# Operand placement offsets for the mix, hidden and low-weight buffers, load order in the hand-scheduled opening, and the entry to the down projection

A Trainium2 kernel in Tile, reviewed for correctness before it was run.

## The reference

~~~python
import jax, jax.numpy as jnp
from jax import lax
import numpy as np
D_MODEL = 2048
BATCH = 1
SEQ = 256
DEPTH = 1
N_META = 16
CHUNK = 128
MIX_DIM = D_MODEL
N_RET_HEADS = 8
RET_HEAD_DIM = 128
RET_DIM = N_RET_HEADS * RET_HEAD_DIM
N_FOX_HEADS = 8
FOX_HEAD_DIM = 128
FOX_DIM = N_FOX_HEADS * FOX_HEAD_DIM
IN_DIM = 4 * RET_DIM + 3 * FOX_DIM + N_FOX_HEADS
D_FF = 5632
CONV_WIDTH = 3
ROPE_BASE = 10000.0
NORM_EPS = 1e-6
kernel_name = "hymba_retention_fox_convffn_block"
def _rmsnorm(x, gain):
    x32 = x.astype(jnp.float32)
    y = x32 * lax.rsqrt(jnp.mean(x32 * x32, axis=-1, keepdims=True) + NORM_EPS)
    return (y * gain.astype(jnp.float32)).astype(x.dtype)
def _heads(t, n_heads):
    b, l, _ = t.shape
    return t.reshape(b, l, n_heads, -1).transpose(0, 2, 1, 3)
def _rotary(t, pos):
    d = t.shape[-1]
    inv_freq = 1.0 / (ROPE_BASE ** (jnp.arange(0, d, 2, dtype=jnp.float32) / d))
    ang = pos[:, None] * inv_freq[None, :]
    cos, sin = jnp.cos(ang), jnp.sin(ang)
    t1, t2 = t[..., : d // 2], t[..., d // 2:]
    return jnp.concatenate([t1 * cos - t2 * sin, t1 * sin + t2 * cos], axis=-1)
def _decay_matrix(log_g, n):
    idx = jnp.arange(n, dtype=jnp.float32)
    diff = idx[:, None] - idx[None, :]
    return jnp.where(diff >= 0, jnp.exp(jnp.maximum(diff, 0.0)[None] * log_g[:, None, None]), 0.0)
def _ret_intra(q, k, v, dmat):
    s = jnp.einsum('bhid,bhjd->bhij', q, k) * dmat[None]
    return jnp.einsum('bhij,bhjv->bhiv', s, v)
def _retention(q, k, v, log_g):
    b, h, l, dv = v.shape
    m = N_META
    out_m = _ret_intra(q[:, :, :m], k[:, :, :m], v[:, :, :m], _decay_matrix(log_g, m))
    zeta_m = jnp.exp((m - 1 - jnp.arange(m, dtype=jnp.float32))[None, :] * log_g[:, None])
    state0 = jnp.einsum('bhjd,bhjv,hj->bhdv', k[:, :, :m], v[:, :, :m], zeta_m)
    n_chunks = (l - m) // CHUNK
    def to_chunks(t):
        return t[:, :, m:].reshape(b, h, n_chunks, CHUNK, t.shape[-1]).transpose(2, 0, 1, 3, 4)
    pos_c = jnp.arange(CHUNK, dtype=jnp.float32)
    d_c = _decay_matrix(log_g, CHUNK)
    xi = jnp.exp((pos_c + 1.0)[None, :] * log_g[:, None])
    zeta = jnp.exp((CHUNK - 1.0 - pos_c)[None, :] * log_g[:, None])
    g_chunk = jnp.exp(CHUNK * log_g)[None, :, None, None]
    def step(state, qkv):
        qc, kc, vc = qkv
        o = _ret_intra(qc, kc, vc, d_c) + jnp.einsum('bhid,bhdv,hi->bhiv', qc, state, xi)
        state = g_chunk * state + jnp.einsum('bhjd,bhjv,hj->bhdv', kc, vc, zeta)
        return state, o
    _, o = lax.scan(step, state0, (to_chunks(q), to_chunks(k), to_chunks(v)))
    o = o.transpose(1, 2, 0, 3, 4).reshape(b, h, n_chunks * CHUNK, dv)
    return jnp.concatenate([out_m, o], axis=2)
def _forgetting_attention(q, k, v, log_f):
    l = q.shape[2]
    scale = q.shape[-1] ** -0.5
    cum = jnp.cumsum(log_f, axis=-1)
    bounds = [0, N_META] + [N_META + CHUNK * (i + 1) for i in range((l - N_META) // CHUNK)]
    outs = []
    for s, e in zip(bounds[:-1], bounds[1:]):
        logits = jnp.einsum('bhqd,bhkd->bhqk', q[:, :, s:e], k[:, :, :e]).astype(jnp.float32) * scale
        logits = logits + cum[:, :, s:e, None] - cum[:, :, None, :e]
        causal = jnp.arange(s, e)[:, None] >= jnp.arange(e)[None, :]
        p = jax.nn.softmax(jnp.where(causal[None, None], logits, -jnp.inf), axis=-1)
        outs.append(jnp.einsum('bhqk,bhkd->bhqd', p.astype(v.dtype), v[:, :, :e]))
    return jnp.concatenate(outs, axis=2)
def _head_groupnorm(o, gain):
    mu = jnp.mean(o, axis=-1, keepdims=True)
    var = jnp.mean(jnp.square(o - mu), axis=-1, keepdims=True)
    y = (o - mu) * lax.rsqrt(var + NORM_EPS)
    b, h, l, d = o.shape
    return y.transpose(0, 2, 1, 3).reshape(b, l, h * d) * gain.astype(jnp.float32)
def _causal_dwconv(u, w, bias):
    kw = w.shape[0]
    l = u.shape[1]
    up = jnp.pad(u, ((0, 0), (kw - 1, 0), (0, 0)))
    y = bias
    for i in range(kw):
        y = y + w[i] * up[:, i:i + l]
    return y
def setup_inputs(seed: int = 0) -> dict:
    key = jax.random.key(seed)
    ks = jax.random.split(key, 16)
    f32 = jnp.float32
    x = jax.random.normal(ks[0], (BATCH, SEQ, D_MODEL), f32)
    meta_tokens = jax.random.normal(ks[1], (N_META, D_MODEL), f32)
    norm1_gain = 1.0 + 0.01 * jax.random.normal(ks[2], (DEPTH, D_MODEL), f32)
    w_in = jax.random.normal(ks[3], (DEPTH, D_MODEL, IN_DIM), f32) * D_MODEL ** -0.5
    b_forget = (jnp.linspace(1.0, 5.0, N_FOX_HEADS, dtype=f32)[None, :]
                + 0.1 * jax.random.normal(ks[4], (DEPTH, N_FOX_HEADS), f32))
    ret_norm_gain = 1.0 + 0.01 * jax.random.normal(ks[5], (DEPTH, RET_DIM), f32)
    w_out = jax.random.normal(ks[6], (DEPTH, MIX_DIM, D_MODEL), f32) * MIX_DIM ** -0.5
    norm2_gain = 1.0 + 0.01 * jax.random.normal(ks[7], (DEPTH, D_MODEL), f32)
    w_up = jax.random.normal(ks[8], (DEPTH, D_MODEL, 2 * D_FF), f32) * D_MODEL ** -0.5
    conv_w = jax.random.normal(ks[9], (DEPTH, CONV_WIDTH, 2 * D_FF), f32) * CONV_WIDTH ** -0.5
    conv_b = 0.01 * jax.random.normal(ks[10], (DEPTH, 2 * D_FF), f32)
    w_down = jax.random.normal(ks[11], (DEPTH, D_FF, D_MODEL), f32) * D_FF ** -0.5
    final_norm_gain = 1.0 + 0.01 * jax.random.normal(ks[12], (D_MODEL,), f32)
    return {"x": x, "meta_tokens": meta_tokens, "norm1_gain": norm1_gain, "w_in": w_in,
            "b_forget": b_forget, "ret_norm_gain": ret_norm_gain, "w_out": w_out,
            "norm2_gain": norm2_gain, "w_up": w_up, "conv_w": conv_w, "conv_b": conv_b,
            "w_down": w_down, "final_norm_gain": final_norm_gain}
def reference(x, meta_tokens, norm1_gain, w_in, b_forget, ret_norm_gain, w_out,
              norm2_gain, w_up, conv_w, conv_b, w_down, final_norm_gain):
    b = x.shape[0]
    f32 = jnp.float32
    h = jnp.concatenate([jnp.broadcast_to(meta_tokens[None].astype(x.dtype), (b, N_META, D_MODEL)), x], axis=1)
    l = h.shape[1]
    pos = jnp.arange(l, dtype=f32)
    log_g = jnp.log1p(-jnp.exp2(-5.0 - jnp.arange(N_RET_HEADS, dtype=f32)))
    split_at = np.cumsum([RET_DIM] * 4 + [FOX_DIM] * 3)[:].tolist()
    for layer in range(DEPTH):
        a = _rmsnorm(h, norm1_gain[layer])
        proj = a @ w_in[layer]
        r_q, r_k, r_v, r_g, f_q, f_k, f_v, f_f = jnp.split(proj, split_at, axis=-1)
        rq = _rotary(_heads(r_q, N_RET_HEADS).astype(f32), pos)
        rk = _rotary(_heads(r_k, N_RET_HEADS).astype(f32), pos) * RET_HEAD_DIM ** -0.5
        rv = _heads(r_v, N_RET_HEADS).astype(f32)
        ret = _head_groupnorm(_retention(rq, rk, rv, log_g), ret_norm_gain[layer])
        ret = (jax.nn.silu(r_g.astype(f32)) * ret).astype(x.dtype)
        log_f = jax.nn.log_sigmoid(f_f.astype(f32) + b_forget[layer].astype(f32)).transpose(0, 2, 1)
        fox = _forgetting_attention(_heads(f_q, N_FOX_HEADS), _heads(f_k, N_FOX_HEADS),
                                    _heads(f_v, N_FOX_HEADS), log_f)
        fox = fox.transpose(0, 2, 1, 3).reshape(b, l, FOX_DIM).astype(x.dtype)
        h = h + jnp.concatenate([ret, fox], axis=-1) @ w_out[layer]
        c = _rmsnorm(h, norm2_gain[layer])
        u = _causal_dwconv(c @ w_up[layer], conv_w[layer], conv_b[layer])
        gate, val = jnp.split(u, 2, axis=-1)
        h = h + (jax.nn.silu(gate) * val) @ w_down[layer]
    out = _rmsnorm(h, final_norm_gain)
    return out[:, N_META:]
_first_inputs = setup_inputs
def setup_inputs(seed=0):
    import zlib
    import numpy as np
    out = dict(_first_inputs(seed))
    spreads = {}
    factors = {'norm1_gain': 5.872,
     'ret_norm_gain': 8.0,
     'norm2_gain': 8.0,
     'conv_b': 8.0,
     'final_norm_gain': 5.809}
    for name, (base, spread) in spreads.items():
        noise = np.random.default_rng([zlib.crc32(name.encode()), seed]).standard_normal(out[name].shape)
        drawn = base * np.exp(spread * noise) if base else spread * noise
        out[name] = __import__('jax').numpy.asarray(drawn.astype(out[name].dtype))
    for name, factor in factors.items():
        out[name] = (out[name] * factor).astype(out[name].dtype)
    return out
_narrow_inputs = setup_inputs
def setup_inputs(seed=0):
    out = dict(_narrow_inputs(seed))
    wider = {'ret_norm_gain': 4.65, 'norm2_gain': 5.07, 'conv_b': 5.13, 'final_norm_gain': 6.54}
    for name, times in wider.items():
        mean = out[name].mean()
        out[name] = (mean + times * (out[name] - mean)).astype(out[name].dtype)
    return out
_drawn_inputs = setup_inputs
def setup_inputs(seed=0):
    import zlib
    import numpy as np
    out = dict(_drawn_inputs(seed))
    spreads = {}
    factors = {}
    for name, (base, spread) in spreads.items():
        noise = np.random.default_rng([zlib.crc32(name.encode()), seed]).standard_normal(out[name].shape)
        drawn = base * np.exp(spread * noise) if base else spread * noise
        out[name] = __import__('jax').numpy.asarray(drawn.astype(out[name].dtype))
    for name, factor in factors.items():
        out[name] = (out[name] * factor).astype(out[name].dtype)
    return out
~~~

## The kernel before

This version passed the check below.

~~~python
from contextlib import ExitStack
import concourse.bass as bass
import concourse.tile as tile
from concourse import mybir
from concourse._compat import with_exitstack
from concourse.masks import make_identity
F32 = mybir.dt.float32
F32R = mybir.dt.float32r
AF = mybir.ActivationFunctionType
ALU = mybir.AluOpType
AX = mybir.AxisListType
P = 128
D = 2048
KT = D // P
META = 16
SEQ = 256
L = META + SEQ
Q0 = META - 2
NQ = L - Q0
NH = 8
FF = 5632
FT = FF // P
QT = 86
CH = 8
GPAD = 48
ROW = 576
HROW = 320
XOFF = 304
MOFF = 4
HOFF = 44
EPS = 1e-6
HSCALE = P ** -0.5
BIG = 3.0e38
WARM = 8
RT = ((0, P), (P, P), (2 * P, L - 2 * P))
XT = ((0, Q0 + QT), (Q0 + QT, QT), (Q0 + 2 * QT, QT))
@with_exitstack
def block(ctx: ExitStack, tc: tile.TileContext, xT_d, vec_d, wf_d, bf_d, trig_d, decay_d, mask_d,
          win_d, wout_d, wup_d, wdown_d, out_d):
    nc = tc.nc
    const = ctx.enter_context(tc.tile_pool(name="const", bufs=1))
    act = ctx.enter_context(tc.tile_pool(name="act", bufs=1))
    small = ctx.enter_context(tc.tile_pool(name="small", bufs=1))
    wp = ctx.enter_context(tc.tile_pool(name="wp", bufs=4))
    ps = ctx.enter_context(tc.tile_pool(name="ps", bufs=4, space=bass.MemoryType.PSUM))
    pa = ctx.enter_context(tc.tile_pool(name="pa", bufs=4, space=bass.MemoryType.PSUM))
    vec = const.tile([P, 40 + 352 + 8], F32, name="vec")[:, :40 + 352]
    xT = act.tile([P, KT, L + 1], F32, name="xT")
    g2, gf, rgn = vec[:, 0:16], vec[:, 16:32], vec[:, 32:40]
    cw = vec[:, 40:40 + 264].rearrange("p (w n) -> p w n", w=3)
    cb = vec[:, 40 + 264:]
    ident = const.tile([P, P], F32, name="ident")
    make_identity(nc, ident)
    ones = const.tile([P, P], F32, name="ones")
    nc.vector.memset(ones, 1.0)
    mean = const.tile([P, P], F32R, name="mean")
    nc.vector.tensor_scalar(out=mean, in0=ones, scalar1=1.0 / P, scalar2=None, op0=ALU.mult)
    eps = const.tile([P, 1], F32, name="eps")
    nc.vector.memset(eps, EPS)
    warm = pa.tile([P, 512], F32, tag="pa", name="warm")
    for _ in range(WARM):
        nc.tensor.matmul(warm[:, :P], ones, ones, start=True, stop=True)
    def split_weights(src, nk=CH):
        raw = wp.tile([P, CH, P], F32, tag="raw", name="raw", bufs=4)
        hi = wp.tile([P, CH, P], F32R, tag="hi", name="hi")
        lo = wp.tile([P, CH, P], F32R, tag="lo", name="lo")
        nc.sync.dma_start(raw[:, :nk], src)
        nc.scalar.copy(out=hi[:, :nk], in_=raw[:, :nk])
        nc.vector.tensor_tensor(out=lo[:, :nk], in0=raw[:, :nk], in1=hi[:, :nk].bitcast(F32),
                                op=ALU.subtract)
        return hi, lo
    def product(out, w, x, start, stop):
        (wh, wl), (xh, xl) = w, x
        nc.tensor.matmul(out, wh, xh, start=start, stop=False)
        nc.tensor.matmul(out, wh, xl, start=False, stop=False)
        nc.tensor.matmul(out, wl, xh, start=False, stop=stop)
    def project(out, src, xh, xl, chunks=((0, CH), (CH, CH)), start=True, stop=True, ahead=None):
        for i, (c, nk) in enumerate(chunks):
            hi, lo = split_weights(src[:, c:c + nk], nk)
            if i == 0 and ahead is not None:
                nc.tensor.matmul(ahead[0], hi[:, 0], ahead[1], start=True, stop=True)
            for k in range(nk):
                product(out, (hi[:, k], lo[:, k]), (xh[:, c + k], xl[:, c + k]),
                        start and i == 0 and k == 0, stop and i == len(chunks) - 1 and k == nk - 1)
    def rsqrt(out, src, scale, v, tmp):
        nc.scalar.activation(out=out, in_=src, func=AF.Sqrt, bias=eps[:src.shape[0]], scale=scale)
        nc.vector.tensor_scalar(out=v, in0=src, scalar1=scale, scalar2=EPS, op0=ALU.mult, op1=ALU.add)
        nc.vector.reciprocal(out=out, in_=out)
        nc.vector.tensor_tensor(out=tmp, in0=out, in1=out, op=ALU.mult)
        nc.vector.scalar_tensor_tensor(out=tmp, in0=v, scalar=-0.5, in1=tmp, op0=ALU.mult, op1=ALU.mult)
        nc.vector.scalar_tensor_tensor(out=out, in0=tmp, scalar=1.5, in1=out, op0=ALU.add, op1=ALU.mult)
    def rms_rows(parts, n, w, between=None):
        nt = n // w
        pc = pa.tile([P, 512], F32, tag="pa", name="pc")
        for t in range(nt):
            for j, part in enumerate(parts):
                nc.tensor.matmul(pc[:w, t:t + 1], part[:, t * w:(t + 1) * w], ones[:, 0:1],
                                 start=j == 0, stop=j == len(parts) - 1)
        v, r, tmp = (small.tile([P, 4], F32, tag=f"rms{j}", name=f"rms{j}")[:w, :nt] for j in range(3))
        rsqrt(r, pc[:w, :nt], 1.0 / D, v, tmp)
        if between is not None:
            between()
        pr = pa.tile([P, 512], F32, tag="pa", name="pr")
        for t in range(nt):
            nc.tensor.transpose(out=pr[:, t * w:(t + 1) * w], in_=r[:, t:t + 1].broadcast_to([w, P]),
                                identity=ident[:w, :w])
        return pr[:, :n]
    late = ctx.enter_context(tc.tile_pool(name="late", bufs=2))
    mixes = ExitStack()
    mp = mixes.enter_context(tc.tile_pool(name="mp", bufs=1))
    rows = [mp.tile([P, KT, ROW], F32R, name=n) for n in ("hirows", "lorows")]
    xh, xl = (r[:, :, XOFF:XOFF + L] for r in rows)
    mixh, mixl = (r[:, :, MOFF:MOFF + NQ] for r in rows)
    with ExitStack() as early:
        ap = early.enter_context(tc.tile_pool(name="ap", bufs=1))
        at = early.enter_context(tc.tile_pool(name="at", bufs=2))
        wf = ap.tile([P, KT, NH], F32, name="wf")
        wfs = ap.tile([P, KT, 32 + NH], F32R, name="wfs")
        bf = ap.tile([NH, 1], F32, name="bf")
        rot = ap.tile([P, 2, L], F32, name="rot")
        r1 = ap.tile([P, L], F32, name="r1")
        r1s = ap.tile([P, L], F32, name="r1s")
        mask = ap.tile([P, 3, L], F32, name="mask")
        nc.gpsimd.memset(wfs[:, :, NH:32].bitcast(F32), 0.0)
        heads = [ps.tile([P, 512], F32, tag="ps", name=n) for n in ("first", "second", "third", "fourth")]
        first, second, third, fourth = heads
        sources = [(win_d[m], n0) for m, n0 in ((32, Q0), (40, 0), (48, 0), (33, Q0))]
        pf = pa.tile([P, 512], F32, tag="pa", name="pf")
        squares = ap.tile([P, NH, L], F32, tag="heads", name="squares")
        ss = squares[:, :4]
        pieces = [(j, c, nk) for c, nk in ((0, 4), (4, 4), (CH, CH)) for j in range(3)] + [(3, 0, CH), (3, CH, CH)]
        raws, his, los = {}, {}, {}
        def load_x(k, w, engine=nc.sync):
            engine.dma_start(xT[:, k:k + w], xT_d[:, k:k + w])
        def load_w(i):
            j, c, nk = pieces[i]
            raws[i] = wp.tile([P, CH, P], F32, tag="raw", name="raw", bufs=4)
            nc.sync.dma_start(raws[i][:, :nk], sources[j][0][:, c:c + nk])
        def split_w(i):
            nk = pieces[i][2]
            his[i] = wp.tile([P, CH, P], F32R, tag="hi", name="hi")
            los[i] = wp.tile([P, CH, P], F32R, tag="lo", name="lo")
            nc.scalar.copy(out=his[i][:, :nk], in_=raws[i][:, :nk])
            nc.vector.tensor_tensor(out=los[i][:, :nk], in0=raws[i][:, :nk], in1=his[i][:, :nk].bitcast(F32),
                                    op=ALU.subtract)
        def split_x(k, n):
            for k in range(k, k + n):
                gain = xT[:, k, L:L + 1]
                nc.scalar.activation(out=xh[:, k], in_=xT[:, k, :L], func=AF.Copy, scale=gain)
                nc.vector.scalar_tensor_tensor(out=xl[:, k], in0=xT[:, k, :L], scalar=gain,
                                               in1=xh[:, k].bitcast(F32), op0=ALU.mult, op1=ALU.subtract)
        def gates(k, n):
            for k in range(k, k + n):
                for m in ((k - 1, k) if k == KT - 1 else (k - 1,) if k else ()):
                    nc.tensor.matmul(pf[:NH, :L], wfs[:, m, :NH], xl[:, m], start=False, stop=False)
                nc.tensor.matmul(pf[:32 + NH, :L], wfs[:, k], xh[:, k], start=k == 0, stop=k == KT - 1)
        def tops(i, k=0, n=None):
            j, c, nk = pieces[i]
            n0 = sources[j][1]
            out = heads[j][:, :L - n0]
            for k in range(k, k + (n or nk)):
                nc.tensor.matmul(out, his[i][:, k], xh[:, c + k, n0:], start=c + k == 0, stop=False)
                nc.tensor.matmul(out, his[i][:, k], xl[:, c + k, n0:], start=False, stop=False)
        def rests(i):
            j, c, nk = pieces[i]
            n0 = sources[j][1]
            for k in range(nk):
                nc.tensor.matmul(heads[j][:, :L - n0], los[i][:, k], xh[:, c + k, n0:], start=False,
                                 stop=c + k == KT - 1)
        def square(out, k, n):
            nc.scalar.activation(out=out, in_=xT[:, k:k + n, :L], func=AF.Square)
        def add(out, a, b):
            nc.vector.tensor_tensor(out=out, in0=a, in1=b, op=ALU.add)
        with tc.manual_schedule():
            load_x(0, 1, nc.scalar)
            load_x(1, 1, nc.scalar)
            nc.sync.dma_start(wf, wf_d)
            load_w(0)
            load_x(2, 2)
            load_w(1)
            load_w(2)
            load_x(4, 4)
            load_w(3)
            load_x(8, 4)
            load_x(12, 4)
            nc.scalar.copy(out=wfs[:, :, :NH], in_=wf)
            nc.vector.tensor_tensor(out=wfs[:, :, 32:], in0=wf, in1=wfs[:, :, :NH].bitcast(F32), op=ALU.subtract)
            split_x(0, 2)
            gates(0, 2)
            split_w(0)
            tops(0, 0, 2)
            split_x(2, 2)
            gates(2, 2)
            tops(0, 2, 2)
            split_w(1)
            load_w(4)
            tops(1)
            rests(0)
            split_w(2)
            load_w(5)
            tops(2)
            rests(1)
            split_x(4, 4)
            gates(4, 4)
            split_w(3)
            load_w(6)
            tops(3)
            rests(2)
            square(squares, 0, CH)
            split_w(4)
            load_w(7)
            tops(4)
            rests(3)
            split_w(5)
            load_w(8)
            tops(5)
            rests(4)
            split_x(8, 8)
            gates(8, 8)
            split_w(6)
            load_w(9)
            tops(6)
            rests(5)
            add(ss, ss, squares[:, 4:])
            halves = [ap.tile([P, 4, L], F32, tag="big", name="sq", bufs=2) for _ in range(2)]
            square(halves[0], 8, 4)
            split_w(7)
            load_w(10)
            tops(7)
            rests(6)
            square(halves[1], 12, 4)
            add(ss, ss, halves[0])
            add(ss, ss, halves[1])
            add(ss[:, :2], ss[:, :2], ss[:, 2:])
            sst = late.tile([P, L], F32, tag="s2", name="sst")
            add(sst, ss[:, 0], ss[:, 1])
            split_w(8)
            tops(8)
            split_w(9)
            pr = rms_rows([sst], L, 68, between=lambda: (rests(7), rests(8), tops(9)))
            nc.scalar.copy(out=r1, in_=pr)
            nc.vector.tensor_scalar(out=r1s, in0=r1, scalar1=HSCALE, scalar2=None, op0=ALU.mult)
            split_w(10)
            rests(9)
            tops(10)
            rests(10)
        tc.keep_in_program_order(nc.sync.dma_start(rot, trig_d))
        nc.sync.dma_start(bf, bf_d)
        tc.keep_in_program_order(nc.sync.dma_start(mask, mask_d))
        tc.keep_in_program_order(nc.sync.dma_start(vec, vec_d))
        zl = late.tile([NH, L], F32, tag="t", name="zl")
        nc.scalar.copy(out=zl, in_=pf[32:32 + NH, :L])
        z = late.tile([NH, L], F32, tag="t", name="z")
        nc.vector.tensor_tensor(out=z, in0=pf[:NH, :L], in1=zl, op=ALU.add)
        nc.vector.tensor_tensor(out=z, in0=z, in1=r1[:NH], op=ALU.mult)
        nc.vector.tensor_scalar(out=z, in0=z, scalar1=bf, scalar2=None, op0=ALU.add)
        e = late.tile([NH, L], F32, tag="t", name="e")
        u = late.tile([NH, L], F32, tag="c", name="u", bufs=3)
        lnu = late.tile([NH, L], F32, tag="c", name="lnu", bufs=3)
        um = late.tile([NH, L], F32, tag="c", name="um", bufs=3)
        ncum = late.tile([NH, L], F32, tag="s2", name="ncum")
        nc.vector.tensor_scalar(out=um, in0=z, scalar1=-1.0, scalar2=None, op0=ALU.mult)
        nc.vector.tensor_tensor(out=e, in0=z, in1=um, op=ALU.min)
        nc.scalar.activation(out=e, in_=e, func=AF.Exp)
        nc.vector.tensor_scalar(out=u, in0=e, scalar1=1.0, scalar2=None, op0=ALU.add)
        nc.scalar.activation(out=lnu, in_=u, func=AF.Ln)
        nc.vector.tensor_scalar(out=um, in0=u, scalar1=-1.0, scalar2=None, op0=ALU.add)
        nc.vector.tensor_tensor(out=e, in0=e, in1=um, op=ALU.subtract)
        nc.vector.reciprocal(out=u, in_=u)
        nc.vector.tensor_tensor(out=e, in0=e, in1=u, op=ALU.mult)
        nc.vector.tensor_tensor(out=lnu, in0=lnu, in1=e, op=ALU.add)
        nc.vector.tensor_scalar(out=z, in0=z, scalar1=-1.0, scalar2=0.0, op0=ALU.mult, op1=ALU.max)
        nc.vector.tensor_tensor(out=lnu, in0=lnu, in1=z, op=ALU.add)
        nc.vector.tensor_tensor_scan(out=ncum, data0=ones[:NH, 0:1].broadcast_to([NH, L]), data1=lnu,
                                     initial=0.0, op0=ALU.mult, op1=ALU.add)
        cumj = ap.tile([P, NH, L], F32, tag="heads", name="cumj")
        for h in range(0, NH, 4):
            row = ap.tile([1, 4, L], F32, tag="big", name="row", bufs=2)
            nc.sync.dma_start(row, ncum[h:h + 4])
            nc.gpsimd.partition_broadcast(cumj[:, h:h + 4].rearrange("p h t -> p (h t)"),
                                          row.rearrange("p h t -> p (h t)"))
        pc = pa.tile([P, 512], F32, tag="pa", name="pc")
        for t in range(3):
            nc.tensor.transpose(out=pc[:QT, t * NH:(t + 1) * NH],
                                in_=ncum[:, Q0 + t * QT:Q0 + (t + 1) * QT], identity=ident[:NH, :NH])
        cumi = ap.tile([QT, 3, NH], F32, name="cumi")
        nc.vector.tensor_copy(cumi, pc[:QT, :3 * NH].rearrange("p (t h) -> p t h", h=NH))
        def fox_head(h, given=()):
            acc = list(given) + [ps.tile([P, 512], F32, tag="ps", name=f"fox{h}_{j}") for j in range(len(given), 3)]
            for a, base, n0 in list(zip(acc, (32, 40, 48), (Q0, 0, 0)))[len(given):]:
                project(a[:, :L - n0], win_d[base + h], xh[:, :, n0:], xl[:, :, n0:])
            qT = at.tile([P, NQ], F32, tag="qT", name="qT")
            nc.vector.tensor_tensor(out=qT, in0=acc[0][:, :NQ], in1=r1s[:, Q0:], op=ALU.mult)
            kT = at.tile([P, L], F32, tag="kT", name="kT")
            nc.vector.tensor_tensor(out=kT, in0=acc[1][:, :L], in1=r1, op=ALU.mult)
            vT = at.tile([P, L], F32, tag="vT", name="vT")
            nc.vector.tensor_tensor(out=vT, in0=acc[2][:, :L], in1=r1, op=ALU.mult)
            probs = []
            for t in range(3):
                n = Q0 + (t + 1) * QT
                nm = at.tile([QT, L], F32, tag="nm", name="nm", bufs=3)
                nc.vector.scalar_tensor_tensor(out=nm[:, :n], in0=cumj[:QT, h, :n],
                                               scalar=cumi[:, t, h:h + 1], in1=mask[:QT, t, :n],
                                               op0=ALU.subtract, op1=ALU.add)
                pl = pa.tile([P, 512], F32, tag="pa", name="pl")
                nc.tensor.matmul(pl[:QT, :n], qT[:, t * QT:(t + 1) * QT], kT[:, :n], start=True, stop=True)
                nl = at.tile([QT, L], F32, tag="nl", name="nl", bufs=3)
                nmax = at.tile([QT, 1], F32, tag="nmax", name="nmax", bufs=3)
                nc.vector.tensor_tensor_reduce(out=nl[:, :n], in0=pl[:QT, :n], in1=nm[:, :n], scale=-1.0,
                                               scalar=BIG, op0=ALU.add, op1=ALU.min, accum_out=nmax)
                pt = at.tile([QT, L], F32, tag="pt", name="pt", bufs=3)
                den = at.tile([QT, 1], F32, tag="den", name="den", bufs=3)
                nc.scalar.activation(out=pt[:, :n], in_=nl[:, :n], func=AF.Exp, bias=nmax, scale=-1.0,
                                     accum_out=den)
                nc.vector.reciprocal(out=den, in_=den)
                nc.vector.tensor_scalar(out=pt[:, :n], in0=pt[:, :n], scalar1=den, scalar2=None, op0=ALU.mult)
                probs.append(pt)
            v = at.tile([P, 3, P], F32, tag="v", name="v")
            pv = pa.tile([P, 512], F32, tag="pa", name="pv")
            for j, (j0, jw) in enumerate(XT):
                nc.tensor.transpose(out=pv[:jw, j * P:(j + 1) * P], in_=vT[:, j0:j0 + jw], identity=ident)
            nc.scalar.copy(out=v[:XT[0][1], 0], in_=pv[:XT[0][1], :P])
            nc.scalar.copy(out=v[:QT, 1:], in_=pv[:QT, P:3 * P].rearrange("p (j d) -> p j d", d=P))
            probT = at.tile([XT[0][1], 3, NQ], F32, tag="probT", name="probT", bufs=1)
            for t in range(3):
                cols = slice(t * QT, (t + 1) * QT)
                pp = pa.tile([P, 512], F32, tag="pa", name="pp")
                for j, (j0, jw) in enumerate(XT[:t + 1]):
                    nc.tensor.transpose(out=pp[:jw, j * QT:(j + 1) * QT], in_=probs[t][:, j0:j0 + jw],
                                        identity=ident[:QT, :QT])
                nc.scalar.copy(out=probT[:, 0, cols], in_=pp[:XT[0][1], :QT])
                if t:
                    nc.scalar.copy(out=probT[:QT, 1:t + 1, cols],
                                   in_=pp[:QT, QT:(t + 1) * QT].rearrange("p (j i) -> p j i", i=QT))
            po = pa.tile([P, 512], F32, tag="pa", name="po")
            for j, (j0, jw) in enumerate(XT):
                i0 = j * QT
                nc.tensor.matmul(po[:, i0:NQ], v[:jw, j], probT[:jw, j, i0:], start=j == 0, stop=j == 2)
            nc.scalar.copy(out=mixh[:, NH + h], in_=po[:, :NQ])
            nc.vector.tensor_tensor(out=mixl[:, NH + h], in0=po[:, :NQ], in1=mixh[:, NH + h].bitcast(F32),
                                    op=ALU.subtract)
        def rotary(out, src, n0):
            half = P // 2
            n = L - n0
            nc.vector.tensor_tensor(out=out, in0=src, in1=rot[:, 0, n0:], op=ALU.mult)
            sw = at.tile([P, L], F32, tag="nm", name="sw", bufs=3)
            for a, b in ((0, half), (half, 0)):
                nc.vector.tensor_tensor(out=sw[a:a + half, :n], in0=src[b:b + half], in1=rot[b:b + half, 1, n0:],
                                        op=ALU.mult)
            nc.vector.tensor_tensor(out=out, in0=out, in1=sw[:, :n], op=ALU.add)
        def ret_head(h):
            acc = [ps.tile([P, 512], F32, tag="ps", name=f"ret{h}_{j}") for j in range(3)]
            for a, base, n0 in zip(acc, (0, 8, 16), (Q0, 0, 0)):
                project(a[:, :L - n0], win_d[base + h], xh[:, :, n0:], xl[:, :, n0:])
            qT = at.tile([P, NQ], F32, tag="qT", name="qT")
            rotary(qT, acc[0][:, :NQ], Q0)
            kT = at.tile([P, L], F32, tag="kT", name="kT")
            rotary(kT, acc[1][:, :L], 0)
            vT = at.tile([P, L], F32, tag="vT", name="vT")
            nc.vector.tensor_tensor(out=vT, in0=acc[2][:, :L], in1=r1, op=ALU.mult)
            v = at.tile([P, 3, P], F32, tag="v", name="v")
            vsum = at.tile([P, 3], F32, tag="vsum", name="vsum")
            pv = pa.tile([P, 512], F32, tag="pa", name="pv")
            for j, (j0, jw) in enumerate(RT):
                nc.tensor.transpose(out=pv[:jw, j * P:(j + 1) * P], in_=vT[:, j0:j0 + jw], identity=ident)
            pv3 = pv[:, :3 * P].rearrange("p (j d) -> p j d", d=P)
            for js, jw in ((slice(0, 2), P), (slice(2, 3), RT[2][1])):
                nc.vector.tensor_reduce(out=vsum[:jw, js], in_=pv3[:jw, js], axis=AX.X, op=ALU.add, negate=True)
            for j, (j0, jw) in enumerate(RT):
                nc.scalar.activation(out=v[:jw, j], in_=pv3[:jw, j], func=AF.Identity, bias=vsum[:jw, j:j + 1],
                                     scale=float(P))
            s = at.tile([P, 3, NQ], F32, tag="s", name="s", bufs=1)
            po = pa.tile([P, 512], F32, tag="pa", name="po")
            for j, (j0, jw) in enumerate(RT):
                i0 = max(j0 - Q0, 0)
                u0 = max(Q0 - j0, 0)
                pst = pa.tile([P, 512], F32, tag="pa", name="pst")
                nc.tensor.matmul(pst[:jw, :NQ - i0], kT[:, j0:j0 + jw], qT[:, i0:], start=True, stop=True)
                nc.vector.tensor_tensor(out=s[:jw, j, i0:], in0=pst[:jw, :NQ - i0],
                                        in1=decay[:jw, h, u0:u0 + NQ - i0], op=ALU.mult)
            for j, (j0, jw) in enumerate(RT):
                i0 = max(j0 - Q0, 0)
                nc.tensor.matmul(po[:, i0:NQ], v[:jw, j], s[:jw, j, i0:], start=j == 0, stop=j == 2)
            o2 = at.tile([P, NQ], F32, tag="nm", name="o2", bufs=3)
            nc.scalar.activation(out=o2, in_=po[:, :NQ], func=AF.Square)
            o2h = at.tile([P, NQ], F32R, tag="o2h", name="o2h", bufs=1)
            o2l = at.tile([P, NQ], F32R, tag="o2l", name="o2l", bufs=1)
            nc.scalar.copy(out=o2h, in_=o2)
            nc.vector.tensor_tensor(out=o2l, in0=o2, in1=o2h.bitcast(F32), op=ALU.subtract)
            pvar = pa.tile([P, 512], F32, tag="pa", name="pvar")
            nc.tensor.matmul(pvar[:, :NQ], mean, o2h, start=True, stop=False)
            nc.tensor.matmul(pvar[:, :NQ], mean, o2l, start=False, stop=True)
            rr = at.tile([P, NQ], F32, tag="pt", name="rr", bufs=3)
            rsqrt(rr, pvar[:, :NQ], 1.0, o2, at.tile([P, NQ], F32, tag="nl", name="rt", bufs=3))
            nc.vector.scalar_tensor_tensor(out=rr, in0=po[:, :NQ], scalar=rgn[:, h:h + 1], in1=rr,
                                           op0=ALU.mult, op1=ALU.mult)
            return rr
        def ret_gate(h, rr):
            acc = ps.tile([P, 512], F32, tag="ps", name=f"ret{h}_g")
            project(acc[:, :NQ], win_d[24 + h], xh[:, :, Q0:], xl[:, :, Q0:])
            gT = at.tile([P, NQ], F32, tag="nl", name="gT", bufs=3)
            nc.vector.tensor_tensor(out=gT, in0=acc[:, :NQ], in1=r1[:, Q0:], op=ALU.mult)
            nc.scalar.activation(out=gT, in_=gT, func=AF.Silu)
            nc.vector.tensor_tensor(out=rr, in0=rr, in1=gT, op=ALU.mult)
            nc.scalar.copy(out=mixh[:, h], in_=rr)
            nc.vector.tensor_tensor(out=mixl[:, h], in0=rr, in1=mixh[:, h].bitcast(F32), op=ALU.subtract)
        for h in range(NH):
            fox_head(h, ((first, second, third), (fourth,))[h] if h < 2 else ())
        decay = ap.tile([P, NH, L], F32, tag="heads", name="decay")
        nc.sync.dma_start(decay, decay_d)
        for j in range(2):
            nc.vector.tensor_tensor(out=rot[:, j], in0=rot[:, j], in1=r1, op=ALU.mult)
        normed = None
        for h in range(NH):
            held, normed = normed, ret_head(h)
            if held is not None:
                ret_gate(h - 1, held)
        ret_gate(NH - 1, normed)
    up = ctx.enter_context(tc.tile_pool(name="up", bufs=1, side="right"))
    hh, hl = (up.tile([P, KT, HROW], F32R, name=n)[:, :, HOFF:HOFF + NQ] for n in ("hh", "hl"))
    ss2 = late.tile([P, NQ], F32, name="ss2", bufs=1)
    for n in range(KT):
        acc = ps.tile([P, 512], F32, tag="ps", name="acc_o")
        project(acc[:, :NQ], wout_d[n], mixh, mixl, ((CH, CH), (0, CH)))
        hn = xT[:, n, Q0:L]
        nc.vector.tensor_tensor(out=hn, in0=acc[:, :NQ], in1=hn, op=ALU.add)
        nc.scalar.activation(out=hh[:, n], in_=hn, func=AF.Copy, scale=g2[:, n:n + 1])
        nc.vector.scalar_tensor_tensor(out=hl[:, n], in0=hn, scalar=g2[:, n:n + 1],
                                       in1=hh[:, n].bitcast(F32), op0=ALU.mult, op1=ALU.subtract)
        if n == 0:
            nc.scalar.activation(out=ss2, in_=hn, func=AF.Square)
        else:
            s2 = late.tile([P, NQ], F32, tag="s2", name="s2")
            nc.scalar.activation(out=s2, in_=hn, func=AF.Square)
            nc.gpsimd.tensor_tensor(out=ss2, in0=ss2, in1=s2, op=ALU.add)
    r2 = late.tile([P, NQ], F32, name="r2", bufs=1)
    nc.scalar.copy(out=r2, in_=rms_rows([ss2], NQ, QT))
    mixes.close()
    gp = ctx.enter_context(tc.tile_pool(name="gp", bufs=1))
    gs = gp.tile([P, GPAD + 2 * FT * SEQ], F32R, name="gs")
    gh, gl = gs[:, GPAD:].rearrange("p (j k t) -> j p k t", j=2, t=SEQ)
    def conv(acc, n):
        t = late.tile([P, NQ], F32, tag="t", name="t")
        nc.vector.tensor_tensor(out=t, in0=acc[:, :NQ], in1=r2, op=ALU.mult)
        c = late.tile([P, SEQ], F32, tag="c", name="c", bufs=3)
        nc.scalar.activation(out=c, in_=t[:, 2:], func=AF.Identity, bias=cb[:, n:n + 1], scale=cw[:, 2, n:n + 1])
        for w in (1, 0):
            nc.vector.scalar_tensor_tensor(out=c, in0=t[:, w:w + SEQ], scalar=cw[:, w, n:n + 1], in1=c,
                                           op0=ALU.mult, op1=ALU.add)
        return c
    for n in range(FT):
        pair = []
        for m in (n, FT + n):
            acc = ps.tile([P, 512], F32, tag="ps", name="acc_u")
            project(acc[:, :NQ], wup_d[m], hh, hl)
            c = conv(acc, m)
            if m == n:
                nc.scalar.activation(out=c, in_=c, func=AF.Silu)
            pair.append(c)
        g, val = pair
        nc.vector.tensor_tensor(out=g, in0=g, in1=val, op=ALU.mult)
        nc.scalar.copy(out=gh[:, n], in_=g)
        nc.vector.tensor_tensor(out=gl[:, n], in0=g, in1=gh[:, n].bitcast(F32), op=ALU.subtract)
    seed = gp.tile([P, 1], F32, name="seed")
    ss3 = gp.tile([P, SEQ], F32, name="ss3")
    y = xT
    for n in range(KT):
        acc = ps.tile([P, 512], F32, tag="ps", name="acc_d")
        project(acc[:, :SEQ], wdown_d[n], gh, gl, [(c, min(CH, FT - c)) for c in range(0, FT, CH)],
                ahead=(acc, gh[:, :2]) if n == 0 else None)
        yn = y[:, n, META:L]
        nc.vector.tensor_tensor(out=yn, in0=acc[:, :SEQ], in1=yn, op=ALU.add)
        if n == 0:
            nc.scalar.activation(out=ss3, in_=yn, func=AF.Square)
            tc.keep_in_program_order(nc.scalar.activation(out=seed, in_=eps, func=AF.Sqrt))
        else:
            s3 = late.tile([P, SEQ], F32, tag="s2", name="s3")
            nc.scalar.activation(out=s3, in_=yn, func=AF.Square)
            if n < KT - 1:
                nc.gpsimd.tensor_tensor(out=ss3, in0=ss3, in1=s3, op=ALU.add)
        nc.gpsimd.tensor_scalar(out=yn, in0=yn, scalar1=gf[:, n:n + 1], scalar2=None, op0=ALU.mult)
    pr = rms_rows([ss3, s3], SEQ, P)
    n = 0
    for w in (1, 1, 2, 2, 2, 2, 2, 2, 2):
        yn = y[:, n:n + w, META:L]
        nc.vector.tensor_tensor(out=yn, in0=yn, in1=pr[:, None, :].broadcast_to([P, w, SEQ]), op=ALU.mult)
        nc.sync.dma_start(out_d[:, n:n + w], yn)
        n += w
def constants():
    import numpy as np
    f = np.float32
    half = P // 2
    inv = (f(1.0) / np.power(f(10000.0), np.arange(0, P, 2, dtype=f) / f(P))).astype(f)
    ang = inv[:, None] * np.arange(L, dtype=f)[None]
    trig = np.empty((P, 2, L), f)
    trig[:half, 0] = trig[half:, 0] = np.cos(ang)
    trig[:half, 1] = np.sin(ang)
    trig[half:, 1] = -np.sin(ang)
    u = np.arange(L)[None] - np.arange(P)[:, None]
    log_g = np.log1p(-np.exp2(-5.0 - np.arange(NH)))
    decay = np.where(u[:, None] >= 0, np.exp(np.maximum(u, 0)[:, None] * log_g[None, :, None]) * (HSCALE / P), 0.0)
    i = Q0 + np.arange(P)[:, None] + QT * np.arange(3)[None]
    mask = np.where(i[:, :, None] >= np.arange(L), 0.0, -1.0e30)
    return trig, decay.astype(f), mask.astype(f)
def kernel(**inputs):
    import numpy as np
    import concourse.bacc as bacc
    from concourse.bass_utils import run_bass_kernel_spmd
    a = {k: np.asarray(v) for k, v in inputs.items()}
    x = np.concatenate([a["meta_tokens"], a["x"][0], a["norm1_gain"]], axis=0)
    cols = lambda v: v.reshape(-1, P).T
    tiles = lambda w: np.ascontiguousarray(w.reshape(w.shape[0] // P, P, -1, P).transpose(2, 1, 0, 3))
    n_main = 7 * NH * P
    w_in = a["w_in"][0]
    trig, decay, mask = constants()
    arrays = {
        "xT": np.ascontiguousarray(x.T.reshape(KT, P, L + 1).transpose(1, 0, 2)),
        "vec": np.ascontiguousarray(np.concatenate(
            [cols(a["norm2_gain"][0]), cols(a["final_norm_gain"]), cols(a["ret_norm_gain"][0])] + [cols(a["conv_w"][0, j]) for j in range(3)]
            + [cols(a["conv_b"][0])], axis=1)),
        "wf": np.ascontiguousarray(w_in[:, n_main:].reshape(KT, P, NH).transpose(1, 0, 2)),
        "bf": np.ascontiguousarray(a["b_forget"][0].reshape(NH, 1)),
        "trig": trig,
        "decay": decay,
        "mask": mask,
        "w_in": tiles(w_in[:, :n_main]),
        "w_out": tiles(a["w_out"][0]),
        "w_up": tiles(a["w_up"][0]),
        "w_down": tiles(a["w_down"][0]),
    }
    nc = bacc.Bacc("TRN2", target_bir_lowering=False, num_devices=1)
    args = [nc.dram_tensor(f"in_{k}", v.shape, mybir.dt.from_np(v.dtype), kind="ExternalInput").ap()
            for k, v in arrays.items()]
    out = nc.dram_tensor("out_T", (P, KT, SEQ), F32, kind="ExternalOutput").ap()
    with tile.TileContext(nc, schedule_with_timeline_sim=True) as tc:
        block(tc, *args, out)
    r = run_bass_kernel_spmd(nc, [{f"in_{k}": v for k, v in arrays.items()}], core_ids=[0])
    got = r.results[0]["out_T"]
    return np.ascontiguousarray(got.transpose(2, 1, 0).reshape(1, SEQ, D))
~~~

## The change

The change moves the high and low halves of the mixer output and of the second norm's output to separate offsets inside their padded rows. It gives the low weight tiles 64 spare columns so that they can be shifted in two phases. In the hand-scheduled opening, the later x loads go behind two weight loads, the small constant tables are queued right after the last weight load, and the last weight split runs before the first norm's row statistics. The down projection now opens with two throwaway matmuls instead of one, and its sum of squares reuses the slot of the earlier one so that SBUF use stays level.

~~~diff
--- before.py
+++ after.py
@@ -25,10 +25,11 @@
 GPAD = 48
 ROW = 576
 HROW = 320
 XOFF = 304
-MOFF = 4
-HOFF = 44
+MOFF = (35, 20)
+HOFF = (11, 60)
+WOFF = 36
 EPS = 1e-6
 HSCALE = P ** -0.5
 BIG = 3.0e38
 WARM = 8
@@ -59,12 +60,15 @@
     nc.vector.memset(eps, EPS)
     warm = pa.tile([P, 512], F32, tag="pa", name="warm")
     for _ in range(WARM):
         nc.tensor.matmul(warm[:, :P], ones, ones, start=True, stop=True)
-    def split_weights(src, nk=CH):
+    def low_tile(off=0):
+        lo = wp.tile([P, CH * P + 64], F32R, tag="lo", name="lo")[:, off:off + CH * P]
+        return lo.rearrange("p (k m) -> p k m", m=P)
+    def split_weights(src, nk=CH, off=0):
         raw = wp.tile([P, CH, P], F32, tag="raw", name="raw", bufs=4)
         hi = wp.tile([P, CH, P], F32R, tag="hi", name="hi")
-        lo = wp.tile([P, CH, P], F32R, tag="lo", name="lo")
+        lo = low_tile(off)
         nc.sync.dma_start(raw[:, :nk], src)
         nc.scalar.copy(out=hi[:, :nk], in_=raw[:, :nk])
         nc.vector.tensor_tensor(out=lo[:, :nk], in0=raw[:, :nk], in1=hi[:, :nk].bitcast(F32),
                                 op=ALU.subtract)
@@ -73,13 +77,13 @@
         (wh, wl), (xh, xl) = w, x
         nc.tensor.matmul(out, wh, xh, start=start, stop=False)
         nc.tensor.matmul(out, wh, xl, start=False, stop=False)
         nc.tensor.matmul(out, wl, xh, start=False, stop=stop)
-    def project(out, src, xh, xl, chunks=((0, CH), (CH, CH)), start=True, stop=True, ahead=None):
+    def project(out, src, xh, xl, chunks=((0, CH), (CH, CH)), start=True, stop=True, ahead=(), off=0):
         for i, (c, nk) in enumerate(chunks):
-            hi, lo = split_weights(src[:, c:c + nk], nk)
-            if i == 0 and ahead is not None:
-                nc.tensor.matmul(ahead[0], hi[:, 0], ahead[1], start=True, stop=True)
+            hi, lo = split_weights(src[:, c:c + nk], nk, off)
+            for bank, x in ahead if i == 0 else ():
+                nc.tensor.matmul(bank, hi[:, 0], x, start=True, stop=True)
             for k in range(nk):
                 product(out, (hi[:, k], lo[:, k]), (xh[:, c + k], xl[:, c + k]),
                         start and i == 0 and k == 0, stop and i == len(chunks) - 1 and k == nk - 1)
     def rsqrt(out, src, scale, v, tmp):
@@ -109,9 +113,9 @@
     mixes = ExitStack()
     mp = mixes.enter_context(tc.tile_pool(name="mp", bufs=1))
     rows = [mp.tile([P, KT, ROW], F32R, name=n) for n in ("hirows", "lorows")]
     xh, xl = (r[:, :, XOFF:XOFF + L] for r in rows)
-    mixh, mixl = (r[:, :, MOFF:MOFF + NQ] for r in rows)
+    mixh, mixl = (r[:, :, o:o + NQ] for r, o in zip(rows, MOFF))
     with ExitStack() as early:
         ap = early.enter_context(tc.tile_pool(name="ap", bufs=1))
         at = early.enter_context(tc.tile_pool(name="at", bufs=2))
         wf = ap.tile([P, KT, NH], F32, name="wf")
@@ -138,9 +142,9 @@
             nc.sync.dma_start(raws[i][:, :nk], sources[j][0][:, c:c + nk])
         def split_w(i):
             nk = pieces[i][2]
             his[i] = wp.tile([P, CH, P], F32R, tag="hi", name="hi")
-            los[i] = wp.tile([P, CH, P], F32R, tag="lo", name="lo")
+            los[i] = low_tile()
             nc.scalar.copy(out=his[i][:, :nk], in_=raws[i][:, :nk])
             nc.vector.tensor_tensor(out=los[i][:, :nk], in0=raws[i][:, :nk], in1=his[i][:, :nk].bitcast(F32),
                                     op=ALU.subtract)
         def split_x(k, n):
@@ -180,10 +184,8 @@
             load_w(1)
             load_w(2)
             load_x(4, 4)
             load_w(3)
-            load_x(8, 4)
-            load_x(12, 4)
             nc.scalar.copy(out=wfs[:, :, :NH], in_=wf)
             nc.vector.tensor_tensor(out=wfs[:, :, 32:], in0=wf, in1=wfs[:, :, :NH].bitcast(F32), op=ALU.subtract)
             split_x(0, 2)
             gates(0, 2)
@@ -197,8 +199,10 @@
             tops(1)
             rests(0)
             split_w(2)
             load_w(5)
+            load_x(8, 4)
+            load_x(12, 4)
             tops(2)
             rests(1)
             split_x(4, 4)
             gates(4, 4)
@@ -225,8 +229,10 @@
             halves = [ap.tile([P, 4, L], F32, tag="big", name="sq", bufs=2) for _ in range(2)]
             square(halves[0], 8, 4)
             split_w(7)
             load_w(10)
+            for tile, source in ((bf, bf_d), (rot, trig_d), (mask, mask_d), (vec, vec_d)):
+                nc.sync.dma_start(tile, source)
             tops(7)
             rests(6)
             square(halves[1], 12, 4)
             add(ss, ss, halves[0])
@@ -236,19 +242,15 @@
             add(sst, ss[:, 0], ss[:, 1])
             split_w(8)
             tops(8)
             split_w(9)
+            split_w(10)
             pr = rms_rows([sst], L, 68, between=lambda: (rests(7), rests(8), tops(9)))
             nc.scalar.copy(out=r1, in_=pr)
             nc.vector.tensor_scalar(out=r1s, in0=r1, scalar1=HSCALE, scalar2=None, op0=ALU.mult)
-            split_w(10)
             rests(9)
             tops(10)
             rests(10)
-        tc.keep_in_program_order(nc.sync.dma_start(rot, trig_d))
-        nc.sync.dma_start(bf, bf_d)
-        tc.keep_in_program_order(nc.sync.dma_start(mask, mask_d))
-        tc.keep_in_program_order(nc.sync.dma_start(vec, vec_d))
         zl = late.tile([NH, L], F32, tag="t", name="zl")
         nc.scalar.copy(out=zl, in_=pf[32:32 + NH, :L])
         z = late.tile([NH, L], F32, tag="t", name="z")
         nc.vector.tensor_tensor(out=z, in0=pf[:NH, :L], in1=zl, op=ALU.add)
@@ -416,13 +418,13 @@
             if held is not None:
                 ret_gate(h - 1, held)
         ret_gate(NH - 1, normed)
     up = ctx.enter_context(tc.tile_pool(name="up", bufs=1, side="right"))
-    hh, hl = (up.tile([P, KT, HROW], F32R, name=n)[:, :, HOFF:HOFF + NQ] for n in ("hh", "hl"))
-    ss2 = late.tile([P, NQ], F32, name="ss2", bufs=1)
+    hh, hl = (up.tile([P, KT, HROW], F32R, name=n)[:, :, o:o + NQ] for n, o in zip(("hh", "hl"), HOFF))
+    ss2 = late.tile([P, NQ], F32, tag="ss2", name="ss2", bufs=1)
     for n in range(KT):
         acc = ps.tile([P, 512], F32, tag="ps", name="acc_o")
-        project(acc[:, :NQ], wout_d[n], mixh, mixl, ((CH, CH), (0, CH)))
+        project(acc[:, :NQ], wout_d[n], mixh, mixl, ((CH, CH), (0, CH)), off=WOFF)
         hn = xT[:, n, Q0:L]
         nc.vector.tensor_tensor(out=hn, in0=acc[:, :NQ], in1=hn, op=ALU.add)
         nc.scalar.activation(out=hh[:, n], in_=hn, func=AF.Copy, scale=g2[:, n:n + 1])
         nc.vector.scalar_tensor_tensor(out=hl[:, n], in0=hn, scalar=g2[:, n:n + 1],
@@ -438,8 +440,11 @@
     mixes.close()
     gp = ctx.enter_context(tc.tile_pool(name="gp", bufs=1))
     gs = gp.tile([P, GPAD + 2 * FT * SEQ], F32R, name="gs")
     gh, gl = gs[:, GPAD:].rearrange("p (j k t) -> j p k t", j=2, t=SEQ)
+    def entry(acc):
+        both = gs[:, GPAD:GPAD + 2 * SEQ]
+        return [(acc[:, :w], both[:, :w]) for w in (512, 320)]
     def conv(acc, n):
         t = late.tile([P, NQ], F32, tag="t", name="t")
         nc.vector.tensor_tensor(out=t, in0=acc[:, :NQ], in1=r2, op=ALU.mult)
         c = late.tile([P, SEQ], F32, tag="c", name="c", bufs=3)
@@ -451,9 +456,9 @@
     for n in range(FT):
         pair = []
         for m in (n, FT + n):
             acc = ps.tile([P, 512], F32, tag="ps", name="acc_u")
-            project(acc[:, :NQ], wup_d[m], hh, hl)
+            project(acc[:, :NQ], wup_d[m], hh, hl, off=WOFF)
             c = conv(acc, m)
             if m == n:
                 nc.scalar.activation(out=c, in_=c, func=AF.Silu)
             pair.append(c)
@@ -461,14 +466,14 @@
         nc.vector.tensor_tensor(out=g, in0=g, in1=val, op=ALU.mult)
         nc.scalar.copy(out=gh[:, n], in_=g)
         nc.vector.tensor_tensor(out=gl[:, n], in0=g, in1=gh[:, n].bitcast(F32), op=ALU.subtract)
     seed = gp.tile([P, 1], F32, name="seed")
-    ss3 = gp.tile([P, SEQ], F32, name="ss3")
+    ss3 = late.tile([P, NQ], F32, tag="ss2", name="ss3", bufs=1)[:, :SEQ]
     y = xT
     for n in range(KT):
         acc = ps.tile([P, 512], F32, tag="ps", name="acc_d")
         project(acc[:, :SEQ], wdown_d[n], gh, gl, [(c, min(CH, FT - c)) for c in range(0, FT, CH)],
-                ahead=(acc, gh[:, :2]) if n == 0 else None)
+                ahead=entry(acc) if n == 0 else ())
         yn = y[:, n, META:L]
         nc.vector.tensor_tensor(out=yn, in0=acc[:, :SEQ], in1=yn, op=ALU.add)
         if n == 0:
             nc.scalar.activation(out=ss3, in_=yn, func=AF.Square)
~~~

## The check

The check is the build for the chip, then a run in the instruction-level simulator with its race detector on. The run must end, and the outputs must be finite and agree with the reference within bounds. The ways it can end:

A. it passes
B. a data race: two accesses to the same memory (SBUF, PSUM or DRAM) that nothing orders, a PSUM bank conflict among them
C. a semaphore race: a wait that different increments can meet, or an increment or clear that is not ordered with a wait and can change what the wait sees
D. deadlock or hang: instructions wait on each other for ever, whether the build finds the cycle, the simulator stops, or the run times out
E. NaN or inf turns up in an output or on the way
F. wrong values: finite, but they differ from the reference by more than the check allows
G. a read of memory that was never written or still holds another tile's data, or an access out of bounds
H. the build refuses the kernel: no space, an operand or instruction that the hardware rules do not allow, or a check of the builder such as low-precision accumulation
I. the chip stops the program with an error

## The review, before the run

**SBUF space.** `lo` grows from 4096 to 4352 bytes, and four buffers add 1024 bytes per partition. In the last phase the totals are const 3168, act 17472, small 96, wp 50176, late 9728, gp 90336 and up 40960, which sum to 211936. The old version had the same sum, because `ss3` (1024 bytes) left `gp`. That is under the roughly 208 KiB (212992) that the Trainium skill's SBUF page gives as usable. In the early phase, mp 73728, ap about 28224 and at about 27904 sit on 80640. That is about 210496, which is below the last phase's total. It fits.

**Offsets.**
- `mixh` covers columns 35 to 293 and `mixl` covers 20 to 278. Both end before `XOFF` = 304, so neither touches `xh` or `xl` in the shared rows.
- `hh` covers 11 to 269 and `hl` covers 60 to 318, within `HROW` = 320.
- `low_tile(36)` covers 36 to 1060 of 1088.
- Writers and readers use the same views, so the unwritten padding is never read.

**Alignment.** Offsets 35 and 11 make float32r moving operands start at odd words (140 and 44 bytes). Every earlier start was even. The Trainium skill's SBUF page asks only for a multiple of the element size, which is 4 here. Counts stay even (258, 320, 512) and PSUM outputs still start at column 0. This is the place that deserves the least trust, because only a stricter float32r rule would refuse it.

**Slots in the manual section.**
- `split_w(10)` now precedes `rms_rows`. With four buffers it takes the slots of `his[6]` and `los[6]`. Their last readers, `tops(6)` and `rests(6)`, are both earlier in program order; `rests(6)` follows `tops(7)`.
- `raws[10]` reuses `raws[6]`, which `split_w(6)` frees before `load_w(10)`.
- DVE and ACT reach the norm only after weight piece 10 lands, and nothing that piece needs comes later. There is no cycle.

**Load order.** `load_x(8, 4)` and `load_x(12, 4)` now follow `load_w(5)`, which waits for `split_w(1)`. The first readers of those x slices are `split_x(8, 8)` and the later squares, all below in the program. `split_x(4, 4)` and `square(squares, 0, CH)` use only slices 0 to 7. `load_w(6)` waits for `split_w(2)`, which needs no late x load.

**Constant tables.** `bf`, `rot`, `mask` and `vec` are loaded before any reader is traced. Their slots have no earlier owner. Shapes match: (8,1), (128,2,272), (128,3,272) and (128,392).

**Python scope.** The loop variable `tile` becomes local to `block`. The body uses `tile` only as a method name, the annotation is evaluated at definition, and `kernel` uses the module global. `for bank, x in ahead if i == 0 else ():` parses as a conditional iterable.

**Entry matmuls.** `gs[:, GPAD:GPAD + 512]` is exactly `gh[:, :2]`, written by the ACT copies for n = 0 and 1. Both matmuls use `start=True, stop=True` within one bank. The real group then starts with `start=True`, which by the Trainium skill's PSUM page clears the written bits of the whole bank, so nothing leaks into `acc[:, :SEQ]`. PE runs them in order. Columns 256 and up are never read.

**`ss3` on tag `ss2`, one buffer.** The last readers of `ss2` are the `rms_rows` matmuls before the up projection. The first write of `ss3` is the Square at n = 0 of the down projection. Tile orders that write after the release, and no reader of `ss2` depends on `ss3`. The view `[:, :SEQ]` suits `rms_rows([ss3, s3], SEQ, P)`.

**PSUM pools.** In the opening, `pa` holds warm, `pf`, `pc` and `pr`, four of four buffers as before. `ps` holds the four heads.

**Float32r producers.** Every matmul input in a moved buffer is still written through a float32r view, by ACT or DVE. `low_tile` keeps dtype F32R.

**Numerics.** No arithmetic changes, and each accumulation keeps its order of terms. Results should match the old version.

Chances: A 88%, B 2%, C 1%, D 3%, E 0.5%, F 1%, G 1%, H 3%, I 0.5%.

Forecast: A.

## The result

The version passed the check. It also gave the right result on a Trainium2 chip.

## Which parts matter

Each of these was run through the same check:

- the change without its part at lines 184 to 229 (from `load_x(8, 4)`) of the kernel before: was refused by the build ("  line 538, in kernel: with tile.TileContext(nc, schedule_with_timeline_sim=True) as tc:")

## Why

The version passed the check and also gave the right result on a Trainium2 chip. One run with a part left out was refused by the build. The slips named below are otherwise not run.

**Constant tables.** The change deletes the four loads after the hand-scheduled section, such as `tc.keep_in_program_order(nc.sync.dma_start(rot, trig_d))`. It replaces them with `for tile, source in ((bf, bf_d), (rot, trig_d), (mask, mask_d), (vec, vec_d)):` after `load_w(10)`. Deletion and replacement lie in different hunks.

The left-out part covers lines 184 to 229, so it removes the new loop, while the deletion further down stays. In that variant nothing loads `bf`, `rot`, `mask` or `vec`, yet `z`, `nm`, `rotary` and `conv` read them. The one write left among the four is the in-place product of `rot` with `r1`, which reads `rot` itself. The refusal names the `with tile.TileContext(...)` line, not the `block(tc, *args, out)` line, which fits a failure on leaving the context. Tile gives a tile its slot at its first write, so the tiles that are read but never written, `bf`, `mask` and `vec`, are the likely cause. The printed line does not state the reason.

**Late x loads.** `load_x(8, 4)` and `load_x(12, 4)` stand behind `load_w(5)` on the sync queue. `raws[5]` takes the slot of `raws[1]`, freed by `split_w(1)`, which needs no late slice. The first reader is `split_x(8, 8)`, below in the code. Behind `load_w(10)` they would have stood after their reader. That load also waits for `split_w(6)`, which follows `split_x(8, 8)` on ScalarE. The left-out run put these loads back in their old place too, but its missing table loads keep it from telling anything about the move.

**`split_w(10)` moved up.** The high and low tiles have four slots each, so piece 10 takes those of piece 6. `tops(6)` and `rests(6)` are already above it. Had splits 8, 9 and 10 all stood above `rests(6)`, the low tile of piece 10 would have waited for a reader placed later in the code.

**Offsets.** `mixh` ends at 35 + 258 = 293, before `XOFF` = 304. That matters because `ret_gate` writes `mixh` while later heads still read `xh`. An offset above 46 would have overwritten `xh` columns. `hl` ends at 60 + 258 = 318 of 320, and the low weights at 36 + 1024 = 1060 of 1088. Writers and readers share each view, so the padding is never read. The odd starts 35 and 11 are accepted by build, simulator and chip.

**Entry matmuls.** `gs[:, GPAD:GPAD + 2 * SEQ]` is exactly the first two slices of `gh`, both written. Without `GPAD` the window would have included 48 columns that nothing writes. The first real product has `start=True`, so it overwrites what the two throwaway matmuls left in `acc[:, :SEQ]`. Columns 256 and up of that bank are not read.

**Slot shared by `ss2` and `ss3`.** The last readers of `ss2` are the matmuls of `rms_rows([ss2], NQ, QT)`. `ss3` is first written at n = 0 of the last loop. Nothing that frees `ss2` depends on `ss3`, so the single buffer is safe.

**The name `tile`.** The loop makes `tile` local to `block`. Inside that function it appears otherwise only as a method name, as in `wp.tile`. A use of the module there before the loop would have failed.

The evidence does not settle whether the new offsets or the second entry matmul gain any time. Nor was `ss3` tried in its old place. By count the last phase would then need 212960 bytes, more than the about 212,800 that a kernel can use, so the move was likely needed for space.

## On a chip

Odd-word starts for TensorE operands would have been open after a simulator pass alone, since the SBUF page that the review names lists no TensorE reads among its alignment measurements. The reported chip result closes that for the offsets used here. No timing on the chip is shown.

## The review in hindsight

The forecast was right. The deciding steps were the slot count for `split_w(10)`, "Their last readers, `tops(6)` and `rests(6)`, are both earlier in program order", and the offset ends checked against `XOFF` and `HROW`. The place given the least trust, the odd float32r starts, was held to the element-size rule, and both the simulator and the chip agreed.

One point was thinner than it could have been. "`bf`, `rot`, `mask` and `vec` are loaded before any reader is traced" is correct. It does not say that the old loads were deleted in another hunk, so the new loop is now the only load of all four tiles. The refused run, which most likely failed for that reason, suggests that the two edits must stand together.

## What to carry to other kernels

When a change moves loads, pair each deleted load with its replacement, even across distant hunks, and confirm that every tile still has a writer ahead of its first reader. When a split or load moves up in a hand-ordered section, number the slots of its tag and check that the last readers of the earlier tile are already above it. When operands move inside a shared buffer, compute start plus length against the neighbour that is still live. A run with a part left out tells about that part only if the remaining code still makes sense without it.
